# A change to a kernel

A Trainium2 kernel in raw Bass. Each change is traced through the code before it is run; then its result is given, and at the end why.

## The inputs

From the reference program:

~~~python
D_MODEL = 1024
BATCH = 1
SEQ = 256
DEPTH = 2
N_GROUPS = 4
GROUP_W = D_MODEL // N_GROUPS
EPS = 1e-6
MLSTM_HEADS = 4
MLSTM_DH = GROUP_W // MLSTM_HEADS
MLSTM_CONV = 4
MLSTM_CHUNK = 64
MLA_HEADS = 4
MLA_NOPE = 64
MLA_ROPE = 32
MLA_V = GROUP_W // MLA_HEADS
MLA_Q_RANK = 192
MLA_KV_RANK = 128
ROPE_BASE = 10000.0
Q_BLOCK = 128
GLA_HEADS = 4
GLA_DK = GROUP_W // (2 * GLA_HEADS)
GLA_DV = GROUP_W // GLA_HEADS
GLA_GATE_RANK = 16
GLA_TAU = 16.0
GLA_CHUNK = 64
CONV_CH = GROUP_W
CONV_WIDTH = 31
D_FF = 256 * ((8 * D_MODEL // 3 + 255) // 256)
N_EXPERTS = 8
TOP_K = 2
MOE_BLOCK = 256
N_DENSE = (DEPTH + 1) // 2
N_MOE = DEPTH // 2
IN_SPLITS = (
    2 * MLSTM_HEADS * MLSTM_DH,
    MLSTM_HEADS * MLSTM_DH,
    MLSTM_HEADS * MLSTM_DH,
    2 * MLSTM_HEADS,
    MLA_Q_RANK,
    MLA_KV_RANK,
    MLA_ROPE,
    GLA_HEADS * GLA_DK,
    GLA_HEADS * GLA_DK,
    GLA_HEADS * GLA_DV,
    GLA_HEADS * GLA_DV,
    GLA_GATE_RANK,
    2 * CONV_CH,
)
~~~

The reference program's inputs, by name, type and shape:

~~~text
x: float32 [1, 256, 1024]
positions: int32 [1, 256]
norm1_g: float32 [2, 1024]
w_in: float32 [2, 1024, 2680]
mlstm_conv_w: float32 [2, 4, 512]
mlstm_conv_b: float32 [2, 512]
mlstm_gate_b: float32 [2, 8]
mla_q_norm_g: float32 [2, 192]
mla_w_uq: float32 [2, 192, 384]
mla_kv_norm_g: float32 [2, 128]
mla_w_ukv: float32 [2, 128, 512]
gla_w_alpha: float32 [2, 16, 128]
gla_b_alpha: float32 [2, 128]
conv_w: float32 [2, 31, 256]
conv_b: float32 [2, 256]
conv_ln_g: float32 [2, 256]
conv_ln_b: float32 [2, 256]
fuse_g: float32 [2, 1024]
w_out: float32 [2, 1024, 1024]
norm2_g: float32 [2, 1024]
ffn_w_gate: float32 [1, 1024, 2816]
ffn_w_up: float32 [1, 1024, 2816]
ffn_w_down: float32 [1, 2816, 1024]
moe_router: float32 [1, 1024, 8]
moe_w_gate: float32 [1, 8, 1024, 2816]
moe_w_up: float32 [1, 8, 1024, 2816]
moe_w_down: float32 [1, 8, 2816, 1024]
final_norm_g: float32 [1024]
~~~

## The kernel

This version passes the check below. Parts that the changes do not touch are left out, as marked.

~~~python
import math
from contextlib import ExitStack
import numpy as np
import concourse.bass as bass
from concourse import mybir
F32 = mybir.dt.float32
F32R = mybir.dt.float32r
I32 = mybir.dt.int32
U32 = mybir.dt.uint32
ALU = mybir.AluOpType
ACT = mybir.ActivationFunctionType
AX_X = mybir.AxisListType.X
LN_EXP = "natural_log_exp_and_others"
P = 128
# ... lines 15 to 37 left out
def in_columns(name):
    return sum(w for _, w in W_IN_PIECES[name][0])
# ... lines 40 to 67 left out
SEG = 256
HALF_JOBS = (1, 4, 7)
# ... lines 70 to 75 stand in the diff
    return 3 if j in HALF_JOBS else 5
def before_of(j, count):
    return sum(count(m) for m in range(j))
# ... lines 79 to 87 left out
    at = RING_PLACE[v]
# ... lines 89 to 97 left out
    def done(self, ins):
        self.n += 1
        ins.then_inc(self.sem, 1)
    def wait(self, lag=0):
        if self.n > lag:
            self.eng.wait_ge(self.sem, self.n - lag)
def build(nc, x, positions, norm1_g, w_in, mlstm_conv_w, mlstm_conv_b, mlstm_gate_b,
# ... lines 105 to 108 left out
    DEPTH, D, _ = w_in.shape
    S = x.shape[1]
    TT = S // P
    KD = D // P
# ... lines 113 to 115 left out
    E = moe_w_gate.shape[1]
    LEVELS = 3
# ... lines 118 to 125 left out
    def sb(name, shape, dt=F32, where=ctx):
        return where.enter_context(nc.sbuf_tensor(name, shape, dt))
    with ctx:
        with ExitStack() as part:
# ... lines 130 to 141 left out
            with ExitStack() as tokens:
                qtok = sb("qtok", [P, TT, 4, 96], F32, tokens)
                ktok = sb("ktok", [P, TT, 4, 96], F32, tokens)
# ... lines 145 to 158 left out
        h = sb("h", [P, TT, D])
        ident = sb("ident", [P, P])
        ones = sb("ones", [P, S])
        iota = sb("iota", [P, P])
# ... lines 163 to 166 left out
        with ExitStack() as part:
# ... lines 168 to 173 left out
            job_of = sb("job_of", [P, E], F32, part)
            order_f = sb("order_f", [P, E], F32, part)
# ... lines 176 to 185 stand in the diff
        gate_b = sb("gate_b", [P, DEPTH, 8])
        with ExitStack() as part:
# ... lines 188 to 208 left out
        turn = sb("turn", [P, 2, TT, 16])
# ... lines 210 to 223 left out
        idx8 = sb("idx8", [P, TT, 8], U32)
# ... lines 225 to 227 left out
        w1 = sb("w1", [P, TT])
        w2 = sb("w2", [P, TT])
# ... lines 230 to 236 stand in the diff
        keycol = sb("keycol", [P, TT])
        wcol = sb("wcol", [P, TT])
        wslot = sb("wslot", [P, 1])
        tokcode = sb("tokcode", [P, 16])[:, 0:TT]
        with ExitStack() as part:
            un = sb("un", [P, TT, D], F32, part)
# ... lines 243 to 250 left out
        with ExitStack() as part:
            over_x = sb("over_x", [P, TT, D], F32, part)
        with ExitStack() as part:
            un_slot = sb("un_slot", [P, PIECE], F32, part)
        keep_un = ctx.enter_context(nc.sbuf_tensor("keep_un", [P, TT, D], F32))
        with ExitStack() as part:
            y = sb("y", [P, TT, D], F32, part)
# ... lines 258 to 279 left out
        with ExitStack() as part:
# ... lines 281 to 285 left out
            zeros = sb("zeros", [P, D], F32, part)
        with ExitStack() as part:
            rank_slot = sb("rank_slot", [P, PIECE], F32, part)
            raw_slots = sb("raw_slots", [P, 2, PIECE], F32, part)
            with ExitStack() as norms:
                norm_sq = sb("norm_sq", [P, D], F32, norms)
            fin_g = sb("fin_g", [P, D], F32, part)
            size_f = 4 * (1024 + 1024 + 4096 + 1024 - 96)
        ctx.enter_context(nc.sbuf_tensor("keep_b", [P, max(size_b, size_f) // 4 + 96], F32))
# ... lines 295 to 302 stand in the diff
        uTl = sb("uTl", [P, KD, S], F32R)
        with ExitStack() as part:
# ... lines 305 to 311 left out
            over = sb("over", [P, LEVELS, E], F32, part)
# ... lines 313 to 322 left out
            by_slot = sb("by_slot", [P, 3, E], F32, part)
            by_part = sb("by_part", [P, 3, 3, E], F32, part)
# ... lines 325 to 346 stand in the diff
        PAIR_BANKS = {"l": (2, 1), "rg": (6, 5), "vo": (0, 3)}
        ROUTE_BANKS, LOGITS_BANKS, LOGITT_BANKS = ((0, 1), (4, 2)), (0, 1), (3, 6)
# ... lines 349 to 352 left out
        SCATTER_BANKS = (0, 1, 2, 3)
# ... lines 354 to 365 left out
        table = u32[:, :, P:2 * P]
        xT = spare[:, :, P:2 * P]
        by_quad = xs.rearrange("p (b k) (q c) -> p q b k c", b=2, q=4)
        pairs = spare[:, 0:4, P:2 * P].rearrange("p (t k) c -> p t k c", t=TT)
        sems = {}
        for name in (
# ... lines 372 to 374 left out
                "h_ready", "rstd_ready", "un_ready", "norm_tr", "uth_ready", "utl_ready",
# ... lines 376 to 384 left out
                "conf_n", "conf_ln", "conf_sig", "y_c", "out_half",
                                "silu_ready", "hid_ready", "hid_tr", "hTh_ready",
                "hTl_ready", "logit_ready", "router_ready", "route_consts", "logit_mm", "lt_ready", "first_T", "x_act", "x_dve", "egap_ready", "routed_ready",
# ... lines 388 to 394 stand in the diff
        s = sems
# ... lines 396 to 414 left out
        def steps_before(k):
            return sum(NORM_STEPS[i % 3] for i in range(k))
# ... lines 417 to 422 left out
        def jobs(eng, big, half, finish):
            for j in range(E - 1):
                (half if j in HALF_JOBS else big)(j)
# ... lines 426 to 429 left out
            with eng.If(n_over > 0):
                with eng.Fori(E, n_over + E) as j:
                    half(j, "over")
# ... lines 433 to 436 left out
        def place_of(j, p):
            return (N_FFN * j + p) % DEEP if isinstance(j, int) else OVER_PLACES[p % RING]
        def landed_of(j, p):
            if isinstance(j, int):
# ... lines 441 to 445 left out
        def banks_before(j):
            return CHUNKS + before_of(j, banks_of) if isinstance(j, int) else 3 * j + (CHUNKS + before_of(N_JOBS, banks_of) - 3 * N_JOBS)
        def ends_before(j):
            if isinstance(j, int):
                return before_of(j, lambda m: 2 * (banks_of(m) - 1))
# ... lines 451 to 458 stand in the diff
            return xT if j % 2 else spare[:, :, 0:P]
        def bank_parts(j, b):
            if isinstance(j, int) and j not in HALF_JOBS:
# ... lines 462 to 483 left out
        def bank_ends(runs, whole):
            ends = {}
            for n, (k, f, wide, sg) in enumerate(runs):
                for i, out_ in enumerate(places_of(sg, wide, whole)):
                    ends[out_[0]] = last = (n, i)
# ... lines 489 to 504 left out
        def _(sp):
# ... lines 506 to 565 left out
            def expert(e, j):
# ... lines 567 to 569 left out
                for p, (kind, i) in enumerate(MOE_ORDER):
# ... lines 571 to 591 left out
                    else:
                        src = (wu if kind == "u" else wg)[:, 0, PIECE * i:PIECE * i + PIECE]
                    if isinstance(j, int) and g == N_JOBS * N_FFN - 1:
                        sp.dma_start(dst[:, 0:D], src[:, 0:D]).then_inc(moe_loaded[place_of(j, p)], 16)
                        sp.dma_start(dst[:, D:2 * D], src[:, D:2 * D]).then_inc(s["end_moved"], 16)
# ... lines 597 to 602 left out
            sp.dma_start(fin_g[:, :], bc(final_norm_g.rearrange("(a d) -> a d", a=1), [P, D])).then_inc(s["fin_in"], 16)
# ... lines 604 to 608 left out
            with sp.If(n_over > 0):
                with sp.Fori(E, n_over + E) as j:
                    sp.wait_ge(s["piece_used"], used_of(j - 1, N_FFN - 1))
                    expert(sp.value_load(jobs_i[0:1, bass.ds(j - E, 1)], min_val=0, max_val=E - 1), j)
            sp.wait_ge(s["out_ready"], 2)
            sp.dma_start(out[0, 0:P, :], h[:, 0, :]).then_inc(s["end_moved"], 16)
            sp.wait_ge(s["out_ready"], 3)
            sp.dma_start(out[0, P:2 * P, 512:D], h[:, 1, 512:D]).then_inc(s["end_moved"], 16)
            sp.wait_ge(s["end_moved"], 16 * 4)
        @block.gpsimd
        def _(pool):
# ... lines 620 to 625 left out
            pool.affine_select(out=ident[:, :], in_=ident[:, :], compare_op=ALU.not_equal, fill=1.0,
                               base=0, pattern=[[-1, P]], channel_multiplier=1).then_inc(s["ident_ready"], 1)
# ... lines 628 to 630 left out
            for i in range(16):
                pool.memset(invf[:, i:i + 1], float(np.float32(1.0) / np.float32(10000.0) ** np.float32(i / 16)))
            chain.done(pool.iota(iota[:, :], [[1, P]], base=0, channel_multiplier=0,
# ... lines 634 to 642 stand in the diff
                               base=0, pattern=[[-1, P]], channel_multiplier=1)
            for b in (0, 2):
                pool.affine_select(out=gla_mask[:, b, :], in_=gla_mask[:, b, :], compare_op=ALU.is_ge, fill=0.0,
                                   base=0, pattern=[[1, P]], channel_multiplier=-1)
            pool.affine_select(out=before[:, :], in_=before[:, :], compare_op=ALU.is_ge, fill=0.0,
                               base=-1, pattern=[[1, P]], channel_multiplier=-1).then_inc(s["consts"], 1)
            pool.wait_ge(s["stage_zero"], 1)
            rows = lambda i, n: stage[i:i + n, 0, :]
            for dst, src in [
                    (rows(NORM2, 16), norm2_g.rearrange("l (k p) -> (l k) p", p=P)),
                    (rows(FUSE, 16), fuse_g.rearrange("l (k p) -> (l k) p", p=P)),
                    (rows(CONVB, 4), conv_b.rearrange("l (k p) -> (l k) p", p=P)),
                    (rows(MCONVB, 8), mlstm_conv_b.rearrange("l (k p) -> (l k) p", p=P)),
                    (rows(MCONVW, 32), mlstm_conv_w.rearrange("l i (k p) -> (l i k) p", p=P)),
                    (rows(GLAB, 2), gla_b_alpha),
                    (rows(KVG, 2), mla_kv_norm_g),
                    (rows(QG1, 2), mla_q_norm_g[:, 0:P]),
# ... lines 660 to 665 left out
            def angles():
                c1 = 6.28125
                c2 = float(np.float32(2 * math.pi - c1))
# ... lines 669 to 676 left out
                for i in range(2):
                    chain.done(pool.tensor_scalar(turn[:, i, :, :], ang[:, 0, :, :], 1 / (2 * math.pi),
# ... lines 679 to 681 left out
                for v in (magic, -magic):
                    chain.done(pool.tensor_scalar(turn[:, :, :, :], turn[:, :, :, :], v, None, ALU.add))
# ... lines 684 to 695 left out
            for l in range(DEPTH):
# ... lines 697 to 752 left out
                for i, op in ((0, ALU.subtract), (1, ALU.add)):
                    out_ = slice(64 + 16 * i, 80 + 16 * i)
                    pool.tensor_tensor(qtok[:, :, :, out_], rt[:, 2 * i, :, 0:4, :], rt[:, 2 * i + 1, :, 0:4, :], op)
                    last = pool.tensor_tensor(ktok[:, :, :, out_], bc(rt[:, 2 * i, :, 4:5, :], [P, TT, HEADS, 16]),
# ... lines 757 to 783 left out
                    split_low_out(N_OUT)
                if l == 0:
# ... lines 786 to 794 stand in the diff
                last = pool.memset(job_cap[:, j:j + 1], 32.0 * chunks_of(j))
            last.then_inc(s["consts"], 1)
# ... lines 797 to 814 stand in the diff
            chain.wait()
            for t in range(TT):
# ... lines 817 to 831 stand in the diff
                for q in range(4):
                    chain.done(pool.tensor_copy(by_part[32 * q:32 * q + 32, r, :, :], by_slot[32 * r:32 * r + 32, :, :]))
            for r in range(2):
# ... lines 835 to 849 stand in the diff
                    pool.wait_ge(s["xT_tr"], n - 1)
                else:
                    pool.wait_ge(s["first_T"], 2)
                chain.done(pool.memset(xrows_q[:, 0:chunks_of(n), :], 0.0))
                chain.wait()
# ... lines 855 to 883 stand in the diff
            def split_high(n, width=PIECE):
                act.wait_ge(loaded[SLOT_OF[n]], 32 * FILL_OF[n])
# ... lines 886 to 888 left out
            def tile_rstd(t, k=None, squares=un, halves=False):
                if halves:
                    for i in range(2):
                        act.wait_ge(s["h_ready"], 4 * k + 2 * t + i + 1)
                        at = slice(i * 512, (i + 1) * 512)
                        chain.done(act.activation(squares[:, t, at], h[:, t, at], ACT.Square, accum_out=ss[:, t, i:i + 1]))
                    chain.wait()
                    chain.done(act.activation(ss[:, t, 1:2], ss[:, t, 1:2], ACT.Copy, scale=1.0 / D, bias=EPS))
                    bias = ss[:, t, 1:2]
                else:
                    if k is not None:
                        act.wait_ge(s["h_ready"], 4 * k + 2 * t + 2)
# ... lines 901 to 903 left out
                chain.done(act.activation(lnv[:, t, 0:1], ss[:, t, 0:1], ACT.Ln, bias=bias, scale=1.0 / D))
# ... lines 905 to 940 left out
            def ffn(n0, start):
# ... lines 942 to 946 left out
                for c in range(CHUNKS):
# ... lines 948 to 959 left out
                    last.then_inc(s["hTh_ready"], 1)
# ... lines 961 to 963 left out
            for l in range(DEPTH):
# ... lines 965 to 1000 left out
                for out_, in_ in ((ident_r, ident), (mask_kr, mask_kt), (mask_qr, mask_qt)):
                    last = act.activation(out_[:, :], in_[:, :], ACT.Copy)
                last.then_inc(s["masks_ready"], 1)
# ... lines 1004 to 1010 stand in the diff
                act.activation(zl[:, 1, :], bank[PAIR_BANKS["l"][1]][:, 0:376], ACT.Copy).then_inc(s["zl_ready"], 1)
# ... lines 1012 to 1193 left out
            for t, turned in enumerate((xT, table)):
                act.wait_ge(s["h_ready"], 8 + 2 * t + 2)
# ... lines 1196 to 1205 left out
                act.dma_start(by_row[t, :, :, :], turned).then_inc(s["tokens_written"], 16)
# ... lines 1207 to 1209 left out
            last.then_inc(s["egap_ready"], 1)
            act.preload_act_table(ACT.Silu)
# ... lines 1212 to 1218 stand in the diff
                        at = slice(i * 256, (i + 1) * 256)
                        act.activation(yrows[:, at], bank[ACC_BANKS[0]][:, at], ACT.Copy, scale=twin_w[:, j:j + 1]).then_inc(s["row_ready"], 1)
                    return
                act.activation(yrows[:, 0:512], bank[ACC_BANKS[0]][:, :], ACT.Copy, scale=pair_part[:, 1, j:j + 1]).then_inc(s["row_ready"], 1)
                act.activation(yrows[:, 512:768], bank[ACC_BANKS[1]][:, 0:256], ACT.Copy, scale=by_part[:, 2, 2, j:j + 1]).then_inc(s["row_ready"], 1)
            def silu_bank(j, b, last):
# ... lines 1225 to 1228 left out
                for lo, hi, n, rows in bank_parts(j, b):
                    done = act.activation(by_block(act_out[0:rows, 512 * b + lo:512 * b + hi], n),
                                          by_column(bank[b][0:rows, lo:hi], n), ACT.Silu)
                done.then_inc(s["silu_ready"], 1)
            def hidden_out(j, b):
                act.wait_ge(s["hid_tr"], banks_before(j) + (b + 1))
                if b == 4:
                    for r in range(2):
                        part = slice(64 * r, 64 * r + 64)
                        last = act.activation(hidT[part, 16, 0:64].rearrange("p (s n) -> p s n", s=2),
                                              bank[b][0:64, 0:P].rearrange("p (s h n) -> p h s n", s=2, h=2)[:, r, :, :], ACT.Copy)
                    last.then_inc(s["hTh_ready"], 1)
                    return
                hi = bank_parts(j, b)[-1][1]
                act.activation(hidT[:, 4 * b:4 * b + hi // P, :], bank[b][:, 0:hi].rearrange("p (f n) -> p f n", n=P),
                               ACT.Copy).then_inc(s["hTh_ready"], 1)
# ... lines 1245 to 1259 left out
            def half(j, kind="plain"):
                if kind == "over":
                    act.preload_act_table(ACT.Silu)
                    act.wait_ge(s["added"], 4 * j - 4 * (E - 1))
# ... lines 1264 to 1270 left out
                    act.wait_ge(s["xT_tr"], j)
# ... lines 1272 to 1281 left out
            def finish(n):
                act.preload_act_table_set(LN_EXP)
                act.wait_ge(s["piece_used"], N_FFN * n + MOE0)
                act.activation(yrows[0:64, 0:512], bank[ACC_BANKS[0]][0:64, :], ACT.Copy, scale=wslot[0:64, :]).then_inc(s["yh_ready"], 1)
# ... lines 1286 to 1290 left out
            for i, (t, half) in enumerate(LAST_ORDER):
                act.wait_ge(s["added"], 4 * n_jobs - (4 * E - 1 - i))
# ... lines 1293 to 1302 left out
            act.wait_ge(s["scaled_ready"], 1)
            chain.done(act.activation(h[:, 1, 0:512], scaled[:, :], ACT.Copy, scale=rstd[:, 1, 0:1]))
            chain.wait()
            act.dma_start(out[0, P:2 * P, 0:512], h[:, 1, 0:512]).then_inc(s["end_moved"], 16)
        @block.vector
        def _(dve):
            chain = Chain(dve, s["dve_chain"])
            def split_low(n, width=PIECE):
                dve.wait_ge(s["high_ready"], n + 1)
                to = low[:, n % SPLIT, :]
                dve.tensor_tensor(to[:, 0:width], slot(n)[:, 0:width],
                                  high[:, n % SPLIT, 0:width].bitcast(F32), ALU.subtract).then_inc(s["low_ready"], 1)
# ... lines 1315 to 1337 left out
            def ffn(n0, scale, start):
# ... lines 1339 to 1343 left out
                for c in range(CHUNKS):
# ... lines 1345 to 1354 left out
                    dve.wait_ge(s["hTh_ready"], c + 1)
# ... lines 1356 to 1360 left out
            def add_half(t, half, b, sem, value):
                dve.wait_ge(s[sem], value)
                dst = h[:, t, half * 512:(half + 1) * 512]
                dve.tensor_tensor(dst, bank[b][:, :], dst, ALU.add).then_inc(s["h_ready"], 1)
# ... lines 1365 to 1368 left out
            for l in range(DEPTH):
# ... lines 1370 to 1400 left out
                if l:
# ... lines 1402 to 1405 left out
                    dve.tensor_tensor(low[:, n % SPLIT, PIECE // 2:], slot(n)[:, PIECE // 2:],
                                      high[:, n % SPLIT, PIECE // 2:].bitcast(F32), ALU.subtract).then_inc(s["low_ready"], 1)
# ... lines 1408 to 1447 left out
                dve.scalar_tensor_tensor(out=gb[:, :, 4:8], in0=gb[:, :, 4:8], scalar=0.0, in1=gln[:, :, :],
                                         op0=ALU.min, op1=ALU.subtract).then_inc(s["lf_ready"], 1)
# ... lines 1450 to 1669 left out
            def slot_places():
# ... lines 1671 to 1679 left out
                dve.tensor_copy(place[:, :, :], place_f[:, :, :]).then_inc(s["places_ready"], 1)
# ... lines 1681 to 1721 left out
            def overflow_names():
                chain.done(dve.tensor_tensor(pick[:, :, 0, :], over_eh[:, :, :], bc(iota[:, 0:E].unsqueeze(1), [P, OVER, E]), ALU.mult))
# ... lines 1724 to 1731 left out
            def column(n):
                return slice(n, n + 1) if isinstance(n, int) else bass.ds(n, 1)
            def select(n):
                dve.tensor_copy(keycol[:, :], keys[:, :, column(n)].rearrange("p t a -> p (t a)")).then_inc(s["key_copied"], 1)
                dve.wait_ge(s["key_copied"], n - (E - 2))
                for t in range(TT):
                    for i in range(2):
                        last = dve.tensor_scalar(sel[:, t, 64 * i:64 * i + 64], iota[:, 0:64], keycol[:, t:t + 1], None, ALU.is_equal)
# ... lines 1740 to 1745 left out
            def tokens_turned(n):
                dve.wait_ge(s["tokens_in"], 16 * before_of(n + 1, chunks_of) - 16 * chunks_of(0) + SLOTTED)
                if n > 1:
                    dve.wait_ge(s["piece_used"], used_of(n - 2, 2 * SEGS - 1))
                r = chunks_of(n)
                x = x_of(n)[:, :, 0:32 * r]
                chain.done(dve.transpose(x.rearrange("p k (j n) -> p j k n", j=r), xrows_q[:, 0:r, :].rearrange("p j (k n) -> p j k n", k=KD)))
                chain.wait()
                dve.tensor_tensor(x, x, bc(gains[:, :].unsqueeze(2), [P, KD, 32 * r]), ALU.mult).then_inc(s["xT_tr"], 1)
# ... lines 1755 to 1757 left out
            def gated(j, b, last):
                dve.wait_ge(s["silu_ready"], banks_before(j) + (b + 1))
# ... lines 1760 to 1763 left out
                for lo, hi, n, rows in bank_parts(j, b):
                    part = by_block(act_out[0:rows, 512 * b + lo:512 * b + hi], n)
# ... lines 1766 to 1789 stand in the diff
                    dve.wait_ge(s["selT_tr"], j - (E - 1))
                    select(j)
                    dve.tensor_copy(wcol[:, :], wts[:, :, column(j)].rearrange("p t a -> p (t a)")).then_inc(s["wcol_ready"], 1)
# ... lines 1793 to 1805 stand in the diff
            route_weights()
            load_order()
# ... lines 1808 to 1821 left out
            dve.wait_ge(s["added"], 4 * n_jobs - (4 * E - 3))
            dve.tensor_tensor(scaled[:, :], h[:, 1, 0:512], fin_g[:, 0:512], ALU.mult).then_inc(s["scaled_ready"], 1)
            dve.wait_ge(s["added"], 4 * n_jobs - (4 * E - 4))
            for t, half in ((0, 0), (0, 1), (1, 1)):
                at = slice(half * 512, (half + 1) * 512)
                dve.wait_ge(s["rstd_ready"], 8 + t + 1)
                dve.scalar_tensor_tensor(out=h[:, t, at], in0=h[:, t, at], scalar=rstd[:, t, 0:1], in1=fin_g[:, at],
                                         op0=ALU.mult, op1=ALU.mult).then_inc(s["out_ready"], 1)
        @block.tensor
        def _(pe):
# ... lines 1832 to 1951 left out
            for l in range(DEPTH):
# ... lines 1953 to 2220 left out
                    tile_transposes(2, 0, h, "h_ready", 0, SPLIT_BANKS)
                    out_half(3, 1)
                    ffn(DENSE0,
                        first_half=lambda: tile_transposes(2, 1, h, "h_ready", 0, SPLIT_BANKS),
                        last_half=lambda: tile_transposes(3, 0, un, "un_ready", 4, START_BANKS[1]))
                else:
# ... lines 2227 to 2232 left out
                    def route_transposes(t):
                        for i, b in enumerate(ROUTE_BANKS[t]):
                            pe.wait_ge(s["h_ready"], 8 + 2 * t + i + 1)
# ... lines 2236 to 2276 left out
            pe.wait_ge(s["h_ready"], 12)
            by_k = h[:, :, :].rearrange("q t (p k) -> q t k p", k=KD)
            pe.wait_ge(s["sel_ready"], 1)
            for i, (b, out_) in enumerate(((5, "x_act"), (6, "x_dve"))):
                claim(b, out_, 1)
# ... lines 2282 to 2295 left out
            def gathered_transposes(n):
                pe.wait_ge(s["xs_ready"], 2 * n - 2 * (E - 1))
                for kd in range(KD):
# ... lines 2299 to 2304 stand in the diff
                for t, n_half in LAST_ORDER:
# ... lines 2306 to 2311 stand in the diff
                o = bank[OWN_BANK]
                for t in range(TT):
                    last = pe.transpose(o[:, t * P:(t + 1) * P], sel[:, t, :], ident[:, :])
                if over:
# ... lines 2316 to 2320 left out
            def gates(j, kind, whole):
                x = x_of(j)
# ... lines 2323 to 2328 stand in the diff
                        arrived = p
                        pe.wait_ge(moe_loaded[place_of(j, p)], landed_of(j, p))
                    part = moe_slot(j, p)[:, SEG * (f % 8):SEG * (f % 8 + wide)]
                    if kind == "g" and k == 4 and sg == 0 and isinstance(j, int) and j == 0:
                        pe.wait_ge(s["x_dve"], 1)
                    for i, (b, lo, rows, slots, at, width, columns, opens, shuts) in enumerate(places_of(sg, wide, whole)):
                        if kind == "u" and b not in waited:
                            waited.add(b)
                            pe.wait_ge(s["silu_ready"], banks_before(j) + (b + 1))
                        w = part if columns is None else part.rearrange("p (q s) -> p s q", s=2)[:, columns[0], columns[1]:columns[1] + width]
                        last = pe.matmul(bank[b][lo:lo + rows, at:at + width], x[:, k, slots:slots + rows], w,
# ... lines 2340 to 2344 left out
            def hidden_transposes(j, b):
                pe.wait_ge(s["hid_ready"], banks_before(j) + (b + 1))
# ... lines 2347 to 2351 left out
            def down(j, i, whole, waited, in_two=False):
# ... lines 2353 to 2355 left out
                for part in range(2):
                    first, final = i == 0 and part == 0, i == SEGS - 1 and part == 1
                    if in_two and part == 1:
                        pe.wait_ge(s["end_moved"], 16)
                    for r in range(3 if whole else 1):
                        blk, c = hidden_at(i, r, part, whole)
                        if blk // 4 not in waited:
                            waited.add(blk // 4)
                            pe.wait_ge(s["hTh_ready"], banks_before(j) + (blk // 4 + 1))
                        if not whole:
                            for n in range(2):
                                last = pe.matmul(bank[ACC_BANKS[0]][64 * n:64 * n + 64, :], hidT[:, blk, 64 * c:64 * c + 64],
                                                 w[:, D * part + 512 * n:D * part + 512 * n + 512], start=first, stop=final)
                            continue
                        for q in range(4 if r == 2 else 2):
                            width = 256 if r == 2 else 512
                            lo = 32 * q if r == 2 else 64 * r + 32 * q
                            last = pe.matmul(bank[ACC_BANKS[r // 2]][lo:lo + 32, 0:width], hidT[:, blk, 32 * c:32 * c + 32],
                                             w[:, D * part + width * q:D * part + width * (q + 1)], start=first, stop=final)
                last.then_inc(s["piece_used"], 1)
            def big(j):
                if j:
                    pe.wait_ge(s["xT_tr"], j)
# ... lines 2379 to 2384 left out
                if j:
                    pe.wait_ge(s["row_ready"], results_before(j))
                waited = set()
                for i in range(SEGS):
# ... lines 2389 to 2394 stand in the diff
                    gather(j)
# ... lines 2396 to 2399 left out
                else:
                    pe.wait_ge(s["xT_tr"], j)
                gates(j, "g", False)
                if kind == "last":
# ... lines 2404 to 2407 left out
                if kind != "over":
                    pe.wait_ge(s["row_ready"], results_before(j))
# ... lines 2410 to 2415 stand in the diff
_INS = ['x', 'positions', 'norm1_g', 'w_in', 'mlstm_conv_w', 'mlstm_conv_b', 'mlstm_gate_b', 'mla_q_norm_g',
        'mla_w_uq', 'mla_kv_norm_g', 'mla_w_ukv', 'gla_w_alpha', 'gla_b_alpha', 'conv_w', 'conv_b', 'conv_ln_g',
        'conv_ln_b', 'fuse_g', 'w_out', 'norm2_g', 'ffn_w_gate', 'ffn_w_up', 'ffn_w_down', 'moe_router',
        'moe_w_gate', 'moe_w_up', 'moe_w_down', 'final_norm_g']
def kernel(**inputs):
# ... lines 2421 to 2426 left out
    for name in _INS:
        a = _np.ascontiguousarray(inputs[name])
        arrays[f"in_{name}_dram"] = a
        args.append(nc.dram_tensor(f"in_{name}_dram", a.shape, _mybir.dt.from_np(a.dtype), kind="ExternalInput").ap())
    out = nc.dram_tensor("out_0_dram", inputs["x"].shape, _mybir.dt.from_np(_np.dtype("float32")), kind="ExternalOutput").ap()
# ... lines 2432 to 2434 left out
~~~

## The check

Each version is built for the chip and then run in the instruction-level simulator with its race detector on. The run must end, and the outputs must be finite and agree with the reference within bounds. A version can fail by a data race, a semaphore race, a deadlock, NaN or inf, wrong values, a read of memory that it has not written, or a refusal by the build. The simulator fills memory that was never written with NaN and refuses most reads of bytes that still belong to an earlier tile. The race detector takes semaphore waits and drains, with what follows from them, as order. Queue order serves between TensorE's matmuls and transposes, except in the row-tile case below; on another engine it does not order a compute instruction's write after an earlier compute instruction's read, whatever the distance. It also counts as data races, when nothing orders them, two engines on one PSUM bank and 32-partition quadrant, reads included; two matmuls from different row tiles of one tiling mode into one bank and quadrant; and two Pool instructions in which different Q7 cores both read or both write the same 16 partitions, the cores being counted from each operand's start partition. A wait on an engine's compute instruction covers its earlier compute instructions. Most reads of SBUF or PSUM bytes last written under another tensor's name are refused, padding included.

## Change 1, to the kernel above

~~~diff
--- before.py
+++ after.py
@@ -70,6 +70,7 @@
 MOE_ORDER = [(kind, i) for kind in ("g", "u", "d") for i in range(SEGS)]
 assert len(MOE_ORDER) == N_FFN
 LANDED = 16
+ROWS_AT = 4
 def chunks_of(j):
     return 2 if j in HALF_JOBS else 3
 def banks_of(j):
@@ -176,10 +177,7 @@
             order_i = sb("order_i", [P, E], I32, part)
             job_oh = sb("job_oh", [P, E, E], F32, part)
             twin_w = sb("twin_w", [P, E], F32, part)
-            twin_f = sb("twin_f", [P, E], F32, part)
-            twin_idx = sb("twin_idx", [P, E], U32, part)
-            side = sb("side", [P, 1], F32, part)
-            pair_side = sb("pair_side", [P, 1], F32, part)
+            twin_t = sb("twin_t", [P, E], F32, part)
         ctx.enter_context(nc.sbuf_tensor("keep_mask", [P, 3, P], F32))
         before = sb("before", [P, P])
         cols = sb("cols", [P, 3, P])
@@ -230,7 +228,6 @@
         oh = sb("oh", [P, TT, 2, E])
         routed = sb("routed", [P, TT, E], F32R)
         rank1 = sb("rank1", [P, TT, E])
-        rowcode = sb("rowcode", [P, 2, TT])
         quarter = sb("quarter", [P, 1])
         place_f = sb("place_f", [P, TT, 2])
         place = sb("place", [P, TT, 2], U32)
@@ -295,8 +292,7 @@
         with ExitStack() as part:
             with ExitStack() as rows:
                 yrows = sb("yrows", [P, D], F32, rows)
-                back = sb("back", [P, D], F32, rows)
-                xrows = back
+                xrows = sb("xrows", [P, D], F32, rows)
             u32 = sb("u32", [P, KD, S], F32, part)
             spare = sb("spare", [P, KD, S], F32, part)
         uTh = sb("uTh", [P, KD, S], F32R)
@@ -325,22 +321,18 @@
             quad_idx = sb("quad_idx", [P, 3, E], U32, part)
             pair_slot = sb("pair_slot", [P, 2, E], F32, part)
             pair_part = sb("pair_part", [P, 2, E], F32, part)
-            pair_idx = sb("pair_idx", [P, E], U32, part)
-            last_idx = sb("last_idx", [P, E], U32, part)
         high = sb("high", [P, SPLIT, PIECE], F32R)
         with ExitStack() as part:
             low_raw = sb("low_raw", [P, SPLIT, PIECE], F32, part)
         low = sb("low", [P, SPLIT, PIECE], F32R)
-        rows_d = nc.dram_tensor("expert_rows", [2 * S, D], F32, kind="Internal").ap()
         tokens_d = nc.dram_tensor("token_rows", [S, D], F32, kind="Internal").ap()
         tokens_q = tokens_d.rearrange("r (q d) -> (r q) d", q=4)
         xrows_q = xrows[:, :].rearrange("p (j d) -> p j d", j=4)
-        rows_h = rows_d.rearrange("r (n d) -> (r n) d", n=2)
-        rows_q = rows_d.rearrange("r (n d) -> (r n) d", n=4)
+        ones_at = [part[:, 768:1024].rearrange("p (t n) -> p t n", t=TT) for part in (yrows, xrows)]
         SLOT_ROW = P
         slots_d = nc.dram_tensor("slot_rows", [P * E, SLOT_ROW], F32, kind="Internal").ap()
-        ZEROED = 80
-        SLOTTED = 80
+        ZEROED = 16
+        SLOTTED = 96
         bank = [ctx.enter_context(nc.psum_tensor(f"bank{i}", [P, 512], F32)) for i in range(8)]
         NORM_BANKS = (0, 1, 4, 7)
         Z_BANK = {"b": 0, "a": 5, "mq": 5, "mk": 0, "gqk": 4}
@@ -388,7 +380,7 @@
                 "rank_ready", "jobs_ready", "key_copied", "u32_act", "u32_dve", "over_ready", "group_ready", "xs_ready", "tokens_in", "xT_tr", "sel_ready", "selT_tr", "wcol_ready",
                 "bank_done", "fin_in",
                 "gath_ready", "selT_ready", "yh_ready", "yl_ready",
-                "scat_ready", "added", "scaled_ready", "row_ready", "rows_written", "tokens_written", "places_ready", "back_in", "out_ready", "end_moved",
+                "scat_ready", "added", "scaled_ready", "row_ready", "tokens_written", "places_ready", "ones_ready", "rows_added", "out_ready", "end_moved",
                 "act_chain", "dve_chain", "pool_chain"):
             sems[name] = ctx.enter_context(nc.semaphore(name))
         loaded = [ctx.enter_context(nc.semaphore(f"loaded{i}")) for i in range(N_LOADED)]
@@ -451,8 +443,6 @@
             return 4 * j + (before_of(N_JOBS, lambda m: 2 * (banks_of(m) - 1)) - 4 * N_JOBS)
         def results_before(j):
             return 2 * j
-        def scatters_before(j):
-            return before_of(j, lambda m: 1 if m in HALF_JOBS else 2)
         def x_of(j):
             if not isinstance(j, int):
                 return spare[:, :, 0:P]
@@ -634,9 +624,6 @@
                                  allow_small_or_imprecise_dtypes=True))
             chain.wait()
             pool.iota(tokcode[:, :], [[-P, TT]], base=S, channel_multiplier=-1, allow_small_or_imprecise_dtypes=True)
-            for i in range(2):
-                pool.iota(rowcode[:, i, :], [[-2 * P, TT]], base=2 * S - i, channel_multiplier=-2,
-                          allow_small_or_imprecise_dtypes=True)
             pool.affine_select(out=mask_kt[:, :], in_=mask_kt[:, :], compare_op=ALU.is_ge, fill=NEG,
                                base=0, pattern=[[1, P]], channel_multiplier=-1)
             pool.affine_select(out=mask_qt[:, :], in_=mask_qt[:, :], compare_op=ALU.is_ge, fill=NEG,
@@ -786,9 +773,7 @@
                     pool.wait_ge(*mixers_done(0))
                     chain.done(pool.memset(zeros[:, :], 0.0))
                     chain.wait()
-                    for i in range(4):
-                        pool.dma_start(rows_d[i * P:(i + 1) * P, :], zeros[:, :]).then_inc(s["rows_written"], 16)
-                    pool.dma_start(slots_d.rearrange("(p e) c -> p (e c)", e=E), zeros[:, :]).then_inc(s["rows_written"], 16)
+                    pool.dma_start(slots_d.rearrange("(p e) c -> p (e c)", e=E), zeros[:, :]).then_inc(s["tokens_in"], 16)
             pool.wait_ge(*mixers_done(1))
             for j in range(E):
                 pool.memset(job_at[:, j:j + 1], float(JOB_AT[j]))
@@ -797,18 +782,11 @@
             for q in range(4):
                 chain.done(pool.memset(quarter[32 * q:32 * q + 32, :], float(q)))
                 chain.wait()
-            for q in range(2):
-                chain.done(pool.memset(side[64 * q:64 * q + 64, :], float(q)))
-                chain.wait()
-            for q in range(4):
-                chain.done(pool.memset(pair_side[32 * q:32 * q + 32, :], float(q % 2)))
-                chain.wait()
-            pool.wait_ge(s["rows_written"], ZEROED)
+            pool.wait_ge(s["tokens_in"], ZEROED)
             pool.wait_ge(s["tokens_written"], 16 * TT)
             chain.done(pool.memset(pairs[:, :, :, :], 0.0))
             chain.wait()
             pool.wait_ge(s["places_ready"], 1)
-            chain.done(pool.tensor_copy(pairs[:, :, :, 1], rowcode[:, :, :].rearrange("p k t -> p t k")))
             for k, w in enumerate((w1, w2)):
                 chain.done(pool.tensor_copy(pairs[:, :, k, 0], w[:, :]))
                 chain.done(pool.tensor_copy(pairs[:, :, k, 2], tokcode[:, :]))
@@ -817,15 +795,15 @@
                 for k in range(2):
                     pool.indirect_dma_start(slots_d[:, :], bass.IndirectOffsetOnAxis(place[:, t, k:k + 1], 0), pairs[:, t, k, :], None,
                                             bounds_check=P * E - 1, oob_is_err=False).then_inc(s["tokens_in"], 16)
-            pool.wait_ge(s["tokens_in"], 16 * 2 * TT)
+            pool.wait_ge(s["tokens_in"], ZEROED + 16 * 2 * TT)
             pool.dma_start(table[:, :, 0:4], slots_d.rearrange("(p e) c -> p e c", e=E)[:, :, 0:4]).then_inc(s["tokens_in"], 16)
             pool.wait_ge(s["tokens_in"], SLOTTED)
             chain.done(pool.tensor_scalar(by_slot[:, 0, :], table[:, :, 2], -4.0, float(4 * S), ALU.mult, ALU.add))
-            chain.done(pool.tensor_scalar(by_slot[:, 1, :], table[:, :, 1], -4.0, float(8 * S), ALU.mult, ALU.add))
+            chain.done(pool.tensor_scalar(by_slot[:, 1, :], table[:, :, 2], -1.0, float(S), ALU.mult, ALU.add))
             chain.done(pool.tensor_copy(by_slot[:, 2, :], table[:, :, 0]))
-            chain.done(pool.tensor_scalar(twin_f[0:64, :], table[0:64, :, 1], -2.0, float(4 * S), ALU.mult, ALU.add))
+            chain.done(pool.tensor_scalar(twin_t[0:64, :], table[0:64, :, 2], -1.0, float(S), ALU.mult, ALU.add))
             chain.done(pool.tensor_copy(twin_w[0:64, :], table[0:64, :, 0]))
-            chain.done(pool.tensor_scalar(pair_slot[0:64, 0, :], table[0:64, :, 1], -2.0, float(4 * S), ALU.mult, ALU.add))
+            chain.done(pool.tensor_scalar(pair_slot[0:64, 0, :], table[0:64, :, 2], -1.0, float(S), ALU.mult, ALU.add))
             chain.done(pool.tensor_copy(pair_slot[0:64, 1, :], table[0:64, :, 0]))
             chain.wait()
             for r in range(3):
@@ -835,15 +813,11 @@
                 for q in range(2):
                     at = 64 * r + 32 * q
                     chain.done(pool.tensor_copy(pair_part[at:at + 32, :, :], pair_slot[32 * r:32 * r + 32, :, :]))
-            for twin in (twin_f, twin_w):
+            for twin in (twin_t, twin_w):
                 for r in (0, 32):
                     chain.done(pool.tensor_copy(twin[64 + r:96 + r, :], twin[r:r + 32, :]))
             chain.wait()
-            chain.done(pool.tensor_scalar(quad_idx[:, :, :], by_part[:, :, 0, :], quarter[:, 0:1], None, ALU.add))
-            chain.done(pool.tensor_scalar(twin_idx[:, :], twin_f[:, :], side[:, 0:1], None, ALU.add))
-            chain.done(pool.tensor_scalar(pair_idx[:, :], pair_part[:, 0, :], pair_side[:, 0:1], None, ALU.add))
-            chain.wait()
-            pool.tensor_scalar(last_idx[:, :], by_part[:, 2, 1, :], quarter[:, 0:1], None, ALU.add).then_inc(s["places_ready"], 1)
+            pool.tensor_scalar(quad_idx[:, :, :], by_part[:, :, 0, :], quarter[:, 0:1], None, ALU.add).then_inc(s["places_ready"], 1)
             pool.wait_ge(s["places_ready"], 2)
             def gather_rows(n):
                 if n > 1:
@@ -855,29 +829,8 @@
                 for r in range(chunks_of(n)):
                     pool.indirect_dma_start(xrows_q[:, r, :], None, tokens_q[:, :], bass.IndirectOffsetOnAxis(quad_idx[:, r, n:n + 1], 0),
                                             bounds_check=4 * S - 1, oob_is_err=False).then_inc(s["tokens_in"], 16)
-            def scatter_rows(n):
-                if n - 1 in HALF_JOBS:
-                    pool.wait_ge(s["row_ready"], results_before(n))
-                    pool.indirect_dma_start(rows_h[:, :], bass.IndirectOffsetOnAxis(twin_idx[:, n - 1:n], 0), yrows[:, 0:512], None,
-                                            bounds_check=4 * S - 1, oob_is_err=False).then_inc(s["rows_written"], 16)
-                    return
-                pool.wait_ge(s["row_ready"], results_before(n - 1) + 1)
-                pool.indirect_dma_start(rows_h[:, :], bass.IndirectOffsetOnAxis(pair_idx[:, n - 1:n], 0), yrows[:, 0:512], None,
-                                        bounds_check=4 * S - 1, oob_is_err=False).then_inc(s["rows_written"], 16)
-                pool.wait_ge(s["row_ready"], results_before(n))
-                pool.indirect_dma_start(rows_q[:, :], bass.IndirectOffsetOnAxis(last_idx[:, n - 1:n], 0), yrows[:, 512:768], None,
-                                        bounds_check=8 * S - 1, oob_is_err=False).then_inc(s["rows_written"], 16)
             for n in range(1, E):
                 gather_rows(n)
-                scatter_rows(n)
-            by_tile = rows_d.rearrange("(t p k) d -> t p k d", t=TT, k=2)
-            for i in range(2 * TT):
-                if i == 0:
-                    pool.wait_ge(s["rows_written"], ZEROED + 16 * scatters_before(E - 1))
-                    pool.wait_ge(s["xT_tr"], E - 1)
-                else:
-                    pool.wait_ge(s["h_ready"], 12 + i)
-                pool.dma_start(back[:, :], by_tile[i // 2, :, i % 2, :]).then_inc(s["back_in"], 16)
         @block.scalar
         def _(act):
             chain = Chain(act, s["act_chain"])
@@ -1004,7 +957,7 @@
                 if l == 0:
                     split_in("a")
                 else:
-                    act.wait_ge(s["rows_written"], ZEROED)
+                    act.wait_ge(s["tokens_in"], ZEROED)
                 act.wait_ge(s["tile_done"], 3 * l + 1)
                 act.activation(zl[:, 0, :], bank[PAIR_BANKS["l"][0]][:, 0:376], ACT.Copy).then_inc(s["zl_ready"], 1)
                 used("l1")
@@ -1212,7 +1165,8 @@
             def results(n):
                 j = n - 1
                 act.wait_ge(s["places_ready"], 2)
-                act.wait_ge(s["rows_written"], ZEROED + 16 * scatters_before(j))
+                if j:
+                    act.wait_ge(s["scat_ready"], j)
                 act.wait_ge(s["piece_used"], N_FFN * n + MOE0)
                 if j in HALF_JOBS:
                     for i in range(2):
@@ -1766,24 +1720,41 @@
                     done = dve.tensor_tensor(part, by_column(bank[b][0:rows, lo:hi], n), part, ALU.mult)
                 done.then_inc(s["hid_ready"], 1)
             def finish(n):
-                dve.wait_ge(s["h_ready"], 12 + 2 * TT)
                 dve.wait_ge(s["selT_ready"], n - (E - 1))
                 dve.wait_ge(s["piece_used"], N_FFN * n + MOE0)
                 dve.tensor_scalar(yrows[64:P, 0:512], bank[ACC_BANKS[0]][64:P, :], wslot[64:P, :], None, ALU.mult).then_inc(s["yl_ready"], 1)
                 for i, (t, half) in enumerate(LAST_ORDER):
-                    dve.wait_ge(s["scat_ready"], 4 * n - (4 * E - 1 - i))
+                    dve.wait_ge(s["scat_ready"], 4 * n - (4 * E - 1 - i) + E - 1)
                     at = slice(half * 512, (half + 1) * 512)
                     dve.tensor_tensor(h[:, t, at], bank[SCATTER_BANKS[2 * t + half]][:, :], h[:, t, at],
                                       ALU.add).then_inc(s["added"], 1)
-            def add_back(i):
-                dve.wait_ge(s["back_in"], 16 * (i + 1))
-                dve.tensor_tensor(h[:, i // 2, :], back[:, :], h[:, i // 2, :], ALU.add).then_inc(s["h_ready"], 1)
+            def slot_tokens(j):
+                if j > 1:
+                    dve.wait_ge(s["scat_ready"], j - 1)
+                else:
+                    dve.wait_ge(s["places_ready"], 2)
+                tokens = [twin_t] if j - 1 in HALF_JOBS else [pair_part[:, 0, :], by_part[:, 2, 1, :]]
+                for ones_, token in zip(ones_at, tokens):
+                    for t in range(TT):
+                        last = dve.tensor_scalar(ones_[:, t, :], iota[:, :], token[:, j - 1:j], float(-P * t), ALU.subtract, ALU.is_equal)
+                last.then_inc(s["ones_ready"], 1)
+            def add_rows(j):
+                dve.wait_ge(s["tokens_written"], 16 * TT)
+                dve.wait_ge(s["scat_ready"], j)
+                for t in range(TT):
+                    for n_half in range(2):
+                        at = slice(n_half * 512, n_half * 512 + 512)
+                        last = dve.tensor_tensor(h[:, t, at], bank[SCATTER_BANKS[2 * t + n_half]][:, :], h[:, t, at], ALU.add)
+                last.then_inc(s["rows_added"], 1)
             def big(j):
                 if j:
                     tokens_turned(j + 1)
+                    slot_tokens(j)
                 for b in range(5):
                     gated(j, b, 4)
-                if j == 0:
+                if j:
+                    add_rows(j)
+                else:
                     tokens_turned(1)
             def half(j, kind="plain"):
                 if kind == "over":
@@ -1793,13 +1764,14 @@
                     tokens_out(j)
                     dve.wait_ge(s["xT_tr"], j)
                     x_out(x_of(j), P)
-                elif kind == "last":
-                    for i in range(2 * TT):
-                        add_back(i)
                 else:
-                    tokens_turned(j + 1)
+                    if kind != "last":
+                        tokens_turned(j + 1)
+                    slot_tokens(j)
                 for b in range(3):
                     gated(j, b, 2)
+                if kind != "over":
+                    add_rows(j)
             dve.wait_ge(s["first_T"], 2)
             dve.wait_ge(s["moe_in"], 32)
             x_out(x_of(0), 96)
@@ -2299,6 +2271,7 @@
                     last = pe.transpose(bank[5 + kd // 4][:, (kd % 4) * P:(kd % 4 + 1) * P], xs[:, kd, :], ident[:, :])
                 last.then_inc(s["xT_tr"], 1)
             def finish(n):
+                pe.wait_ge(s["rows_added"], E - 1)
                 pe.wait_ge(s["selT_ready"], n - (E - 1))
                 pe.wait_ge(s["yh_ready"], n - (E - 1))
                 pe.wait_ge(s["yl_ready"], n - (E - 1))
@@ -2306,6 +2279,27 @@
                     rows = slice(64 * n_half, 64 * n_half + 64)
                     o = bank[SCATTER_BANKS[2 * t + n_half]][:, :]
                     pe.matmul(o, selT[rows, t, :], yrows[rows, 0:512], start=True, stop=True).then_inc(s["scat_ready"], 1)
+            def rows_to_tokens(j):
+                pe.wait_ge(s["ones_ready"], j)
+                pe.wait_ge(s["hTh_ready"], banks_before(j) + min(4, banks_of(j)))
+                out_ = lambda t, n_half: bank[SCATTER_BANKS[2 * t + n_half]]
+                if j - 1 in HALF_JOBS:
+                    for t in range(TT):
+                        for n in range(2):
+                            rows = slice(64 * n, 64 * n + 64)
+                            last = pe.matmul(out_(t, n)[:, :], ones_at[0][rows, t, :], yrows[rows, 0:512], start=True, stop=True)
+                else:
+                    for turn in range(2):
+                        for r in range(2):
+                            for n in range(2):
+                                t, rows = r ^ turn, slice(64 * r + 32 * n, 64 * r + 32 * n + 32)
+                                pe.matmul(out_(t, n)[:, :], ones_at[0][rows, t, :], yrows[rows, 0:512], start=turn == 0, stop=False)
+                    for turn in range(2):
+                        for q in range(4):
+                            t, rows = q % 2 ^ turn, slice(32 * q, 32 * q + 32)
+                            last = pe.matmul(out_(t, q // 2)[:, 256 * (q % 2):256 * (q % 2) + 256], ones_at[1][rows, t, :],
+                                             yrows[rows, 512:768], start=False, stop=turn == 1)
+                last.then_inc(s["scat_ready"], 1)
             def own_slots(j, over):
                 if not over:
                     pe.wait_ge(s["sel_ready"], 2)
@@ -2323,6 +2317,8 @@
                 runs = [run for k in range(KD) for run in row_runs(k, 5 if whole else 4)]
                 ends = bank_ends(runs, whole)
                 waited, arrived = set(), None
+                if kind == "g" and isinstance(j, int) and j > 1:
+                    pe.wait_ge(s["rows_added"], j - 1)
                 for n, (k, f, wide, sg) in enumerate(runs):
                     p = f // 8 + (SEGS if kind == "u" else 0)
                     if p != arrived:
@@ -2389,6 +2385,8 @@
                     down(j, i, True, waited)
                     if i == 0:
                         hidden_transposes(j, 4)
+                    if i == ROWS_AT and j:
+                        rows_to_tokens(j)
             def half(j, kind="plain"):
                 if kind == "over":
                     pe.wait_ge(s["added"], 4 * j - 4 * (E - 1))
@@ -2410,6 +2408,8 @@
                 waited = set()
                 for i in range(SEGS):
                     down(j, i, False, waited, in_two=kind == "last" and i == SEGS - 1)
+                    if i == ROWS_AT and kind != "over":
+                        rows_to_tokens(j)
             for b in (0, 1, 2, 3, 4):
                 pe.wait_ge(*owner[b])
             jobs(pe, big, half, finish)
~~~

### Trace

**Step 1. Hunks in order.**
- `ROWS_AT = 4` is added.
- `twin_f`, `twin_idx`, `side`, `pair_side` give way to `twin_t`; `rowcode` goes.
- `back` is renamed `xrows`; `pair_idx`, `last_idx`, `rows_d` go.
- `ones_at` views columns 768:1024 of `yrows` and `xrows`; `ZEROED` 16, `SLOTTED` 96.
- Semaphores `rows_written`, `back_in` go; `ones_ready`, `rows_added` arrive.
- Pool: the zero DMA counts on `tokens_in`; tables hold token numbers; scatters and read-back go.
- ACT: waits on `tokens_in`; `results` waits on `scat_ready`.
- DVE: `finish` count shifts by E-1; new `slot_tokens`, `add_rows` (banks 0 to 3, `h`).
- PE: `finish` and `gates` wait on `rows_added`; new `rows_to_tokens` writes banks 0 to 3.

**Step 2. `tokens_in`.** Zero DMA: 16. Four slot scatters: 80, waited as `ZEROED + 16 * 2 * TT` = 80. Table load: 96 = `SLOTTED`. Can the early waits at 16 be met by another DMA? Pool issues the scatters only after its own `wait_ge(s["tokens_in"], ZEROED)`. ACT's wait at 16 sits in layer 1's mixer, and the scatters also wait `tokens_written` 32, which ACT's own later DMAs raise. `tokens_turned(1)` waits 16·(3+2) − 48 + 96 = 128, the total after two gathers. The next gather waits `xT_tr` 1. Each wait is a full total.

**Step 3. `scat_ready`, `ones_ready`, `rows_added`.** `jobs` runs j = 0..6; job 7 is `half(7, "last")` on left-out lines. `rows_to_tokens` runs for j = 1..7, one increment each, reaching 7. `finish(8)` on DVE waits 32 − (31 − i) + 7 = 8 + i, matching PE's four increments after 7. `slot_tokens(j)` raises `ones_ready` to j; PE waits j. `add_rows(j)` raises `rows_added` to j; `gates(j,"g")` waits j − 1, `finish` waits 7. The counts agree.

**Step 4. Is there a cycle?** DVE job j: `slot_tokens(j)` needs `scat_ready` j − 1 (PE job j − 1), then `gated`, then `add_rows(j)` needs PE's `rows_to_tokens(j)`, which needs only `ones_ready` j and `hTh_ready` of job j. PE job j+1 then needs `rows_added` j. ACT `results(n)` waits `scat_ready` n − 1, raised in PE job n − 1. `tokens_turned(j+1)` precedes `slot_tokens(j)` and depends on earlier jobs only. `SEGS` is left out; D_FF = 2816 with two 128-row parts per piece gives 11, so i = 4 is reached. All waits point backwards.

**Step 5. Do banks 0 to 3 have other users at i = 4?** `hidden_out(j, b)` reads bank b on ACT and raises `hTh_ready`. The wait `banks_before(j) + min(4, banks_of(j))` covers b = 0..3 for a big job and b = 0..2 for a half job. In a half job bank 3 was last read by `add_rows(j-1)`, closed by the `rows_added` wait in `gates`; for j = 1 by `hidden_out(0, 3)`, a lower `hTh_ready` count. DVE's `gated` reads precede through `hid_ready` → transposes → `hid_tr`. After i = 4 `down` writes `ACC_BANKS`, whose values are left out; `finish` already uses them beside the scatter banks. The next `gates` writes wait for `add_rows`.

**Step 6. `yrows`, `xrows` and the one-hot columns.** PE waits `row_ready` `results_before(j)` = 2j before `down`, covering `results(j)`. `results(n)` overwrites `yrows` only after `scat_ready` n − 1. `slot_tokens(j)` rewrites after `scat_ready` j − 1. Gathers touch `xrows_q[:, 0:3]`, columns 0:768, disjoint from 768:1024. ACT `finish` writes `yrows[0:64]` after `piece_used` of the last piece, a PE instruction later than `rows_to_tokens(7)`. `ones_at[1]` is written exactly when j − 1 is big, which is when it is read. An empty slot gives token 256, which matches no column. Writers exist under the read names.

**Step 7. `h` on DVE.** `add_rows(1)` writes `h` after `tokens_written` 32 and `scat_ready` 1; PE's `by_k` reads precede in PE order. Does `add_rows(j)` follow `add_rows(j-1)`? PE waits `rows_added` j − 1 before job j and DVE waits `scat_ready` j, which closes it. `finish` is closed through PE's `rows_added` 7.

**Step 8. Row tiles in `rows_to_tokens`, half branch.** This runs for j = 2, 5. n = 0 uses rows 0:64 into banks 0, 2; n = 1 uses rows 64:128 into banks 1, 3. Each bank is written by one row tile only.

**Step 9. Row tiles, big branch.** This runs for j = 1, 3, 4, 6, 7; K = 32, output 128 partitions, so every matmul covers all four quadrants. First loop, as (bank, start row):
- turn 0: (0, 0), (1, 32), (2, 64), (3, 96)
- turn 1: r = 0, t = 1: (2, 0), (3, 32); r = 1, t = 0: (0, 64), (1, 96)

Second loop, `t = q % 2 ^ turn`:
- turn 0: (0, 0), (3·0+2 → t = 1, bank 2, 32), (1, 64), (3, 96)
- turn 1: (2, 0), (0, 32), (3, 64), (1, 96)

Bank 0 is thus written from rows 0, 64, 0, 32; bank 2 from 64, 0, 32, 0.

Does anything order the matmul (bank 2, row 64) of turn 0 before (bank 2, row 0) of turn 1? They are two instructions apart. The sixteen matmuls carry no `then_inc` except the last, and no `wait_ge` or drain stands between the turns. The Trainium skill, page "PSUM — Partial Sum Buffer", states that different row tiles may not access one bank at the same time, that software must synchronise them, and that such pairs raise a collision or give wrong sums. The Trainium skill, page "TensorE: Matmul & The Clock Gate", states that matmuls start and end in program order but that row tiles overlap, starting about 4 ns apart. Queue order therefore does not separate them, and the check excludes it across row tiles. The pair is the same 32-row mode, different row tile, same bank and quadrants, unordered. Sharing a row tile with a neighbour (the first turn-1 matmul reuses row 0) is not a wait.

**Step 10. Accumulation values.** Each bank gets `start=True` once in turn 0 over all 512 columns, then three adds. Loop two: bank 0 columns 0:256 from q = 0 (t = 0) and 256:512 from q = 1 (t = 0, turn 1), as the quarter layout requires. In sequence the sums are right. Bank 0 sees `stop=False` on columns 0:256; `last_mm` has no effect on the chip.

**Step 11. Forecast.** Semaphore counts close, no cycle appears, and SBUF use shrinks. The one fault found is in the big branch of `rows_to_tokens`, first executed at j = 1 because job 0 is big. It is present on every schedule, since no wait exists between the turns. The run is expected to stop there on a PSUM bank conflict between row tiles, first on bank 2 between rows 64:96 and 0:32.

Verdict before the run: it fails with a data race (chance of passing: 12 in 100).

### Result

The version failed with a data race.

~~~text
PsumBankConflict: PSUM bank conflict (core 0): PE WRITE(bank2) and the earlier PE WRITE(bank2) both use PSUM bank 2, partitions 0-31, and nothing orders them: the earlier instruction is PE instruction #3028 and engine PE is only synchronized with PE instructions through #3005. PSUM collision: two Tensor Engine matmuls from different row tiles (stationary operands at SBUF partitions 64 and 0, tiling mode 32x128) write the same PSUM bank quadrant (partitions 0-127 and 0-127) without ordering. The PE array runs different row tiles of one tiling mode concurrently; on trn2 this is NRT error 1004 (PSUM_COLLISION) at 4 or more fp32 columns per matmul and silently wrong sums at 1-2 columns.
Prior Instruction I-8004 :  PE Matmult out=[dt.float32@bank2_set:[[512, 128], [1, 512]]] in=[dt.float32@yrows_set+65536:[[1024, 32], [1, 512]], dt.float32@yrows_set+66432:[[1024, 32], [1, 128]]] start_tensor_calc=True stop_tensor_calc=False tile_size=(32, 128) tile_position=(64, 0) 
Current Instruction I-8006 :  PE Matmult out=[dt.float32@bank2_set:[[512, 128], [1, 512]]] in=[dt.float32@yrows_set:[[1024, 32], [1, 512]], dt.float32@yrows_set+896:[[1024, 32], [1, 128]]] start_tensor_calc=False stop_tensor_calc=False tile_size=(32, 128) tile_position=(0, 0) 
~~~

## Trying a fix

Step 9 of the trace already found this. I-8004 is the turn 0 matmul from row 64 into bank 2, I-8006 the turn 1 matmul from row 0; PE is synchronized only through #3005. All three boundaries between turns need a completion wait; `ones_ready` can count them, since no semaphore is spare.

~~~diff
--- before.py
+++ after.py
@@ -2281,5 +2281,6 @@
                     pe.matmul(o, selT[rows, t, :], yrows[rows, 0:512], start=True, stop=True).then_inc(s["scat_ready"], 1)
             def rows_to_tokens(j):
-                pe.wait_ge(s["ones_ready"], j)
+                turned = j + before_of(j - 1, lambda m: 0 if m in HALF_JOBS else 3)
+                pe.wait_ge(s["ones_ready"], turned)
                 pe.wait_ge(s["hTh_ready"], banks_before(j) + min(4, banks_of(j)))
                 out_ = lambda t, n_half: bank[SCATTER_BANKS[2 * t + n_half]]
@@ -2294,6 +2295,11 @@
                             for n in range(2):
                                 t, rows = r ^ turn, slice(64 * r + 32 * n, 64 * r + 32 * n + 32)
-                                pe.matmul(out_(t, n)[:, :], ones_at[0][rows, t, :], yrows[rows, 0:512], start=turn == 0, stop=False)
+                                last = pe.matmul(out_(t, n)[:, :], ones_at[0][rows, t, :], yrows[rows, 0:512], start=turn == 0, stop=False)
+                        last.then_inc(s["ones_ready"], 1)
+                        pe.wait_ge(s["ones_ready"], turned + turn + 1)
                     for turn in range(2):
+                        if turn:
+                            last.then_inc(s["ones_ready"], 1)
+                            pe.wait_ge(s["ones_ready"], turned + 3)
                         for q in range(4):
                             t, rows = q % 2 ^ turn, slice(32 * q, 32 * q + 32)
~~~

Each turn puts one matmul into each of banks 0 to 3, so its completion wait orders every reuse by another row tile. DVE raises `ones_ready` for the next job only after `scat_ready` of this one, so the 7 + 15 increments come in one order and each wait is exact. The remaining risk is a fault this one hid, such as in `add_rows`, the `stop` flags, or numerical bounds. Chance of passing: 77 in 100.

The patched version passed the check.

The run confirms that three completion waits per big branch clear the conflict, and that no second fault stops the simulator; the patched version was not run on a chip. The patch cures the fault and gives up the overlap of row tiles between turns, while the four matmuls inside a turn stay unordered. That "no semaphore is spare" rests on left-out lines such as the value of `N_LOADED`. The half branch and `finish` need no such wait.

## Why change 1 failed

The rule is in the message and in the Trainium skill, page "PSUM — Partial Sum Buffer", which agree: different row tiles of one tiling mode must not write one bank and quadrant together, and software must order them. At 512 columns a chip would be exposed to error 1004 (not run on a chip). Before the change, indirect DMAs placed the rows of these jobs, and the `finish` matmuls gave each bank one row tile.

The trace in hindsight. Step 9 decided it: listing (bank, start row) per matmul exposed the pair before the run. Steps 3 and 4 hold for the failing version.

Some steps rested on left-out lines: step 3 on job 7 being `half(7, "last")`, step 4 on `SEGS` = 11, step 5 on `ACC_BANKS` lying outside banks 0 to 3. Step 11's "SBUF use shrinks" was never summed. The message shows that i = 4 is reached and that the build accepted the space. The patched version keeps the `hTh_ready` wait and the half-job matmuls, so steps 5 and 8 hold in the simulator. It also keeps the `stop` flags of step 10. The trace named no second fault, and the run showed none.

To carry over. When a change adds matmuls whose operands start at different partitions with fewer than 128 rows, list bank, quadrants and start row for each. Any two of one tiling mode that share a bank and quadrant from different start rows need an order between them, such as a drain or a semaphore wait that covers the completion of the earlier one; TensorE queue order does not serve.
